# A change to a kernel

A Trainium2 kernel in raw Bass. Each change is traced through the code before it is run; then its result is given, and at the end why.

## The inputs

From the reference program:

~~~python
D_MODEL = 1024
BATCH = 1
SEQ = 512
DEPTH = 1
DEC_BATCH = 1
DEC_SEQ = 1024
PAST_LEN = 128
H_RET = 8
DK_RET = 64
DV_RET = 64
RET_CHUNK = 128
H_MLA = 4
MLA_Q_RANK = 256
MLA_KV_RANK = 128
MLA_NOPE = 128
MLA_ROPE = 64
MLA_V = 128
Q_BLOCK = 128
ROPE_BASE = 10000.0
D_MIX = H_RET * DV_RET + H_MLA * MLA_V
D_IN = 2 * H_RET * DK_RET + 2 * H_RET * DV_RET + MLA_Q_RANK + MLA_KV_RANK + MLA_ROPE
N_GROUPS = 4
EXPERTS_PER_GROUP = 8
N_EXPERTS = N_GROUPS * EXPERTS_PER_GROUP
TOP_K = 2
D_EXPERT = 512
MOE_BLOCK = 128
EPS = 1e-6
kernel_name = 'hymba_retnet_mla_hmoe_encoder'
_drawn_inputs = setup_inputs
def setup_inputs(seed: int = 0) -> dict:
    key = jax.random.key(seed)
    ks = jax.random.split(key, 20)
    f32 = jnp.float32
    nrm = lambda k, shape, scale: jax.random.normal(k, shape, f32) * scale
    base_decay = -(5.0 + jnp.arange(H_RET, dtype=f32)) * math.log(2.0)
    return {
        'x_prompt': nrm(ks[0], (BATCH, SEQ, D_MODEL), 1.0),
        'x_sample': nrm(ks[1], (DEC_BATCH, DEC_SEQ, D_MODEL), 1.0),
        'g_mix': 1.0 + nrm(ks[2], (DEPTH, D_MODEL), 0.01),
        'w_in': nrm(ks[3], (DEPTH, D_MODEL, D_IN), D_MODEL ** -0.5),
        'ret_log_decay': base_decay[None, None, :] + nrm(ks[4], (DEPTH, 2, H_RET), 0.1),
        'ret_gn_g': 1.0 + nrm(ks[5], (DEPTH, H_RET * DV_RET), 0.01),
        'mla_q_norm_g': 1.0 + nrm(ks[6], (DEPTH, MLA_Q_RANK), 0.01),
        'w_q_up': nrm(ks[7], (DEPTH, MLA_Q_RANK, H_MLA * (MLA_NOPE + MLA_ROPE)), MLA_Q_RANK ** -0.5),
        'mla_kv_norm_g': 1.0 + nrm(ks[8], (DEPTH, MLA_KV_RANK), 0.01),
        'w_kv_up': nrm(ks[9], (DEPTH, MLA_KV_RANK, H_MLA * (MLA_NOPE + MLA_V)), MLA_KV_RANK ** -0.5),
        'w_out': nrm(ks[10], (DEPTH, D_MIX, D_MODEL), D_MIX ** -0.5),
        'g_ffn': 1.0 + nrm(ks[11], (DEPTH, D_MODEL), 0.01),
        'w_router_group': nrm(ks[12], (DEPTH, D_MODEL, N_GROUPS), D_MODEL ** -0.5),
        'w_router_expert': nrm(ks[13], (DEPTH, D_MODEL, N_EXPERTS), D_MODEL ** -0.5),
        'w_exp_gate': nrm(ks[14], (DEPTH, N_EXPERTS, D_MODEL, D_EXPERT), D_MODEL ** -0.5),
        'w_exp_up': nrm(ks[15], (DEPTH, N_EXPERTS, D_MODEL, D_EXPERT), D_MODEL ** -0.5),
        'w_exp_down': nrm(ks[16], (DEPTH, N_EXPERTS, D_EXPERT, D_MODEL), D_EXPERT ** -0.5),
        'g_final': 1.0 + nrm(ks[17], (D_MODEL,), 0.01),
    }
def setup_inputs(seed=0):
    import zlib
    import numpy as np
    out = dict(_drawn_inputs(seed))
    spreads = {}
    factors = {'g_mix': 3.03,
     'ret_gn_g': 5.763,
     'mla_q_norm_g': 8.0,
     'mla_kv_norm_g': 7.256,
     'g_ffn': 3.097,
     'g_final': 5.744}
    for name, (base, spread) in spreads.items():
        noise = np.random.default_rng([zlib.crc32(name.encode()), seed]).standard_normal(out[name].shape)
        drawn = base * np.exp(spread * noise) if base else spread * noise
        out[name] = __import__('jax').numpy.asarray(drawn.astype(out[name].dtype))
    for name, factor in factors.items():
        out[name] = (out[name] * factor).astype(out[name].dtype)
    return out
~~~

## The kernel

This version passes the check below. Parts that the changes do not touch are left out, as marked.

~~~python
from contextlib import ExitStack
import numpy as np
import concourse.bass as bass
from concourse import mybir
F32 = mybir.dt.float32
F32R = mybir.dt.float32r
BF16 = mybir.dt.bfloat16
I32 = mybir.dt.int32
U32 = mybir.dt.uint32
ALU = mybir.AluOpType
ACT = mybir.ActivationFunctionType
AX = mybir.AxisListType
P = 128
# ... lines 14 to 16 left out
TILES = 12
TOK = TILES * P
HR, DR = 8, 64
# ... lines 20 to 27 left out
class Steps:
    def __init__(self, eng, sem, per):
        self.eng, self.sem, self.per, self.base, self.n = eng, sem, per, 0, 0
    def begin(self, i):
        self.base, self.n = i * self.per, 0
    def end(self):
        assert self.n == self.per, (self.n, self.per)
    def done(self, ins):
        ins.then_inc(self.sem, 1)
        self.n += 1
    def settle(self):
        self.eng.wait_ge(self.sem, self.base + self.n)
    def chain(self, ins):
        self.done(ins)
        self.settle()
def pairs(eng, tiles, body):
    for half in (0, 1):
        body(0, half, False)
    with eng.Fori(1, tiles // 2 - 1) as r:
        for half in (0, 1):
            body(r, half, False)
    for half in (0, 1):
        body(tiles // 2 - 1, half, half == 1)
def settle_waits(eng, tick):
    eng.sem_inc(tick, 1)
# ... lines 53 to 57 left out
    sems = []
# ... lines 59 to 63 left out
def phase_sem(nc, sems, name):
    sems.append(nc.alloc_semaphore(name))
    return sems[-1]
def phase_project(nc, x_all, w_in, g_mix, g_q, g_kv, rope, ident_d, log_decay, gn_g, dist_d, index_d, span_d, mid, mixT):
    with ExitStack() as ctx:
        def sb(name, shape, dt=F32):
            return ctx.enter_context(nc.sbuf_tensor("a_" + name, shape, dt))
        sems = phase_sems(nc, ctx)
        def sem(name):
            return phase_sem(nc, sems, "a_" + name)
        N = TILES
        NST = 6
# ... lines 76 to 79 left out
        late = sb("late", [P, NST, 512])
# ... lines 81 to 92 left out
        index, rate, wk = sb("index", [P, 4]), sb("rate", [P, 2, HR]), sb("wk", [P, 2, HR])
# ... lines 94 to 101 left out
        gate = [late[:, i] for i in range(2)]
# ... lines 103 to 121 left out
        s_raw, s_raw2 = ([sem(f"{n}{i}") for i in range(NST)] for n in ("raw", "raw2_"))
        s_whi, s_wlo = sem("whi"), sem("wlo")
        s_x = [sem("x0"), sem("x1")]
        s_xt, s_hi, s_lo = sem("xt"), sem("hi"), sem("lo")
# ... lines 126 to 128 left out
        s_own, s_ownev, s_scan, s_zero = sem("own"), sem("ownev"), sem("scan"), sem("zero")
# ... lines 130 to 154 left out
        block = ctx.enter_context(nc.Block())
        @block.sync
        def _(sp):
# ... lines 158 to 163 left out
            def load_w(m):
                k, cols, _, _, raw = piece(m)
# ... lines 166 to 219 left out
        def _(pool):
            nc.gpsimd.memset(eps[:], EPS).then_inc(s_eps, 1)
            w_v = w_in.rearrange("(p k) n -> p k n", k=KD)
            for m in range(2 * KD, 5 * KD):
                k, cols, _, _, raw = piece(m)
# ... lines 225 to 248 left out
        def _(pe):
# ... lines 250 to 403 left out
        def _(act):
# ... lines 405 to 408 left out
            def split_w(m):
                k, _, hi, _, raw = piece(m)
# ... lines 411 to 563 left out
        def _(dve):
# ... lines 565 to 570 left out
            def split_w(m):
                k, _, hi, lo, raw = piece(m)
# ... lines 573 to 623 left out
            def scan(t, part):
# ... lines 625 to 627 left out
                for i in due:
                    _, rows, a, b = scan_steps[i]
# ... lines 630 to 785 left out
def phase_latent(nc, mid, w_cat, w_out, rope, ident_d, mixT, w_fold):
    SCALE = float(NOPE + ROPE) ** -0.5
    BLK = TILES // 4
    with ExitStack() as ctx:
        def sb(name, shape, dt=F32):
            return ctx.enter_context(nc.sbuf_tensor("c_" + name, shape, dt))
        sems = phase_sems(nc, ctx)
        def sem(name):
            return phase_sem(nc, sems, "c_" + name)
# ... lines 795 to 806 left out
        nmax, total, share = (sb(n, [P, 2]) for n in ("nmax", "total", "share"))
# ... lines 808 to 823 left out
        s_chi, s_clo, s_zero = sem("chi"), sem("clo"), sem("zero")
        s_m, s_mhi, s_mlo = sem("m"), sem("mhi"), sem("mlo")
        s_v, s_vhi, s_vlo = sem("v"), sem("vhi"), sem("vlo")
        s_q, s_qhi, s_qlo = sem("q"), sem("qhi"), sem("qlo")
# ... lines 828 to 830 left out
        s_s, s_peak, s_exp, s_share, s_pn = sem("s"), sem("peak"), sem("exp"), sem("share"), sem("pn")
# ... lines 832 to 846 left out
        block = ctx.enter_context(nc.Block())
        @block.sync
        def _(sp):
# ... lines 850 to 873 left out
        def _(pe):
# ... lines 875 to 1010 left out
        def _(act):
# ... lines 1012 to 1132 left out
        def _(dve):
# ... lines 1134 to 1244 left out
            def take_lo(u):
                j = u % 4
                for i, c in enumerate(banks(u)):
                    dve.wait_ge(s_phi, done[u] + i + 1)
                    nc.vector.tensor_tensor(pT3_lo[:, 4 * i:4 * i + 4, j * P:(j + 1) * P],
                                            pt[:, c * 512:(c + 1) * 512].rearrange("p (k i) -> p k i", k=4),
                                            pT3_hi[:, 4 * i:4 * i + 4, j * P:(j + 1) * P].bitcast(F32),
                                            ALU.subtract).then_inc(s_plo, 1)
# ... lines 1253 to 1261 left out
NE, NG, EPG = 32, 4, 8
FE = 512
ROWS = TILES * P
MORE = 2 * ROWS // (P + 1)
AHEAD = 5
NBLK = NE + MORE + AHEAD
# ... lines 1268 to 1272 left out
SPLIT_WORDS, PLAIN_WORDS = 27648, 25536
class Map:
    def __init__(self, arena, start):
        self.arena, self.next = arena, start
    def at(self, shape, dt, offset):
        count = 1
# ... lines 1279 to 1289 left out
    def add(self, shape, dt=F32):
        count = 1
# ... lines 1292 to 1296 left out
class Experts:
    def __init__(self, split, plain, sem):
# ... lines 1299 to 1304 left out
        self.raw = place.at([P, 3, 4096], F32, 0)
        self.y_sb = [place.at([P, D], F32, (48 + 4 * i) * KB) for i in range(2)]
        self.xg = [place.at([P, D], F32, (56 + 4 * i) * KB) for i in range(2)]
        self.act_g, self.h_sb = place.at([P, FE], F32, 80 * KB), place.at([P, FE], F32, 82 * KB)
# ... lines 1309 to 1319 stand in the diff
        self.s_raw = [sem(f"raw{j}") for j in range(6)]
# ... lines 1321 to 1327 stand in the diff
        cols = raw_span(j)
        eng.copy(self.w_hi[:, j // 2, cols], self.raw[:, j // 2, cols]).then_inc(self.s_whi[j], 1)
    def lower(self, eng, j, n):
        eng.wait_ge(self.s_whi[j], n + 1)
        cols = raw_span(j)
# ... lines 1333 to 1345 stand in the diff
        x2, h_sb = place.at([P, 2, D], F32, 48 * KB), place.at([P, 2, D], F32, 56 * KB)
        mx, xr = place.at([P, 2, D], F32, 64 * KB), place.at([P, 2, D], F32, 72 * KB)
        hT = place.at([P, D], F32, 80 * KB)
# ... lines 1349 to 1352 left out
        route = sb([P, 2 * NE + 2 * P])
        e_id, e_grp = route[:, 0:NE], route[:, NE:2 * NE]
        before, ones = route[:, 2 * NE:2 * NE + P], route[:, 2 * NE + P:]
# ... lines 1356 to 1359 left out
        g8, g8max, e8 = sb([P, 8]), sb([P, 8]), sb([P, 8])
        g8i, e8i = sb([P, 8], U32), sb([P, 8], U32)
        gf, ef = sb([P, 1]), sb([P, 2])
        mask, pen, lem = sb([P, NE]), sb([P, NE]), sb([P, NE])
        hot = sb([P, 3, NE])
        seen = sb([P, NE])
        prod = sb([P, NE])
# ... lines 1367 to 1375 stand in the diff
        po = [acc[:, 1024 * i:1024 * (i + 1)] for i in range(2)]
        pt = acc[:, 2048:3072]
        pr, pp = acc[:, 3072:3584], acc[:, 3584:4096]
        s_const, s_init, s_zero = sem("const"), sem("init"), sem("zero")
        s_raw = [sem(f"raw{i}") for i in range(3)]
        s_whi, s_wlo = sem("whi"), sem("wlo")
        s_in, s_xr = ([sem(f"{n}{i}") for i in range(2)] for n in ("in", "xr"))
        s_mhi, s_mlo, s_po, s_x2, s_sq, s_root, s_rstd, s_h = (
            sem(n) for n in ("mhi", "mlo", "po", "x2", "sq", "root", "rstd", "h"))
# ... lines 1385 to 1393 stand in the diff
            sp.dma_start(route[:], route_d).then_inc(s_const, 16)
            sp.dma_start(g_row[:], g_ffn.partition_broadcast(P)).then_inc(s_const, 16)
            sp.dma_start(w_r[:, :, 0:NG], w_rg.rearrange("(p k) e -> p k e", k=KD)).then_inc(s_const, 16)
            sp.dma_start(w_r[:, :, NG:], w_re.rearrange("(p k) e -> p k e", k=KD)).then_inc(s_const, 16)
            sp.dma_start(blocks[:].rearrange("p a n -> p (a n)"), blocks_d).then_inc(s_const, 16)
# ... lines 1399 to 1406 left out
            def tile(r, half, last):
# ... lines 1408 to 1418 left out
                if isinstance(r, int) and t in (1, TILES - 2):
                    sp.wait_ge(s_wlo, KD)
                    for j in range(3) if t == 1 else range(3, 6):
                        sp.dma_start(raw[:, j // 2, raw_span(j)],
                                     w_exp[j // 2][0][:, raw_span(j)]).then_inc(ex.s_raw[j], 16)
            pairs(sp, TILES, tile)
        @block.gpsimd
        def _(pool):
            nc.gpsimd.memset(eps[:], EPS).then_inc(s_init, 1)
# ... lines 1428 to 1438 stand in the diff
            pool.dma_start(table.rearrange("(p n) a -> p (n a)", p=P), empty[:]).then_inc(s_tab[1], 16)
            pool.wait_ge(s_tab[1], 16)
            def tile(r, half, last):
                t = 2 * r + half
                pool.wait_ge(s_x2, t + 1)
                settle_waits(pool, s_tick)
                pool.dma_start(x_mid[t], x2[:, half, :]).then_inc(s_keep[half], 16)
                pool.wait_ge(s_h, t + 1)
                settle_waits(pool, s_tick)
                pool.dma_start(h_rows[t], h_sb[:, half, :]).then_inc(s_keep[half], 16)
                if not (isinstance(t, int) and t == 0):
                    enter(t - 1, 1 - half)
            def enter(t, half):
                pool.wait_ge(s_spot, t + 1)
                settle_waits(pool, s_tick)
                for c in range(2):
                    pool.indirect_dma_start(out=table, out_offset=bass.IndirectOffsetOnAxis(
                        ap=spot_i[:, half, c:c + 1], axis=0), in_=entry[:, half, c, :],
                        in_offset=None).then_inc(s_tab[half], 16)
# ... lines 1458 to 1463 left out
        def _(pe):
            pe.wait_ge(s_const, 96)
            def project(t, half):
                pe.wait_ge(s_mlo, t + 1)
                pe.wait_ge(s_x2, t - 1 if not isinstance(t, int) else max(0, t - 1))
# ... lines 1469 to 1482 left out
            def tile(r, half, last):
# ... lines 1484 to 1486 left out
                pe.wait_ge(s_h, t + 1)
# ... lines 1488 to 1504 left out
            pe.matmul(pp[:, 0:NE], ones, seen[:], start=True, stop=True).then_inc(s_count, 1)
        @block.scalar
        def _(act):
            def split(t, r, half):
                act.wait_ge(s_in[half], 16 * (r + 1))
                act.wait_ge(s_po, t - 1 if not isinstance(t, int) else max(0, t - 1))
# ... lines 1511 to 1516 left out
            act.wait_ge(s_init, 1)
            def tile(r, half, last):
# ... lines 1519 to 1526 left out
                if last:
                    act.wait_ge(s_po, TILES)
                    ex.upper(nc.scalar, 0, 0)
                for b in range(2):
# ... lines 1531 to 1542 stand in the diff
            nc.vector.memset(g8[:], -NEVER)
            nc.vector.memset(seen[:], 0.0)
            dve.wait_ge(s_init, 3)
            dve.wait_ge(s_tab[1], 16)
            def split(t, half):
                dve.wait_ge(s_mhi, t + 1)
                nc.vector.tensor_tensor(mT_lo[:, half, :], mx[:, half, :], mT_hi[:, half, :].bitcast(F32),
                                        ALU.subtract).then_inc(s_mlo, 1)
            split(0, 0)
            for k in range(KD):
                dve.wait_ge(s_whi, k + 1)
                nc.vector.tensor_tensor(w_lo[:, k, :], stage[:, k % 3, :], w_hi[:, k, :].bitcast(F32),
# ... lines 1555 to 1561 stand in the diff
                for c in range(2):
                    nc.vector.tensor_tensor(pen[:] if c else prod[:], hot[:, c, :], pp[:, 0:NE], ALU.mult)
                queue_steps.chain(nc.vector.tensor_tensor(seen[:], seen[:], hot[:, 2, :], ALU.add))
# ... lines 1565 to 1577 stand in the diff
                t = 2 * r + half
                steps.begin(t)
# ... lines 1580 to 1582 left out
                nc.vector.tensor_tensor(x2[:, half, :], po[half], xr[:, half, :], ALU.add).then_inc(s_x2, 1)
                dve.wait_ge(s_root, t + 1)
                nc.vector.reciprocal(rstd[:], root[:]).then_inc(s_rstd, 1)
                dve.wait_ge(s_rstd, t + 1)
                nc.vector.scalar_tensor_tensor(out=h_sb[:, half, :], in0=x2[:, half, :], scalar=rstd[:, 0:1],
                                               in1=g_row[:], op0=ALU.mult, op1=ALU.mult).then_inc(s_h, 1)
                if not (isinstance(r, int) and r == TILES // 2 - 1):
                    split(t + 2, half)
                if last:
                    dve.wait_ge(s_x2, TILES)
                    ex.lower(nc.vector, 0, 0)
                if not (isinstance(t, int) and t == 0):
                    queue(t - 1, 1 - half, not (isinstance(t, int) and t == 1))
# ... lines 1596 to 1602 stand in the diff
                settle_waits(dve, s_tock)
                steps.chain(nc.vector.max_index(g8i[:], g8max[:], g8[:]))
                steps.chain(nc.vector.tensor_copy(gf[:], g8i[:, 0:1]))
                steps.chain(nc.vector.tensor_scalar(mask[:], e_grp, gf[:, 0:1], None, ALU.is_equal))
                nc.vector.tensor_tensor(lem[:], pr[:, NG:NG + NE], mask[:], ALU.mult).then_inc(s_rev, 1)
                dve.wait_ge(s_rev, t + 1)
                steps.chain(nc.vector.tensor_scalar(pen[:], mask[:], 1.0, NEVER, ALU.subtract, ALU.mult))
                steps.chain(nc.vector.tensor_tensor(lem[:], lem[:], pen[:], ALU.add))
                settle_waits(dve, s_tock)
# ... lines 1612 to 1643 stand in the diff
            tail.chain(nc.vector.tensor_scalar(many_i[:], pp[:, 0:NE], 1.0, 1.0, ALU.max, ALU.subtract))
            tail.chain(nc.vector.tensor_scalar(many_i[:], many_i[:], 7, None, ALU.logical_shift_right))
# ... lines 1646 to 1651 left out
            tail.chain(nc.vector.tensor_tensor(uses[:], upto[:], many[:].unsqueeze(1).broadcast_to(shape), ALU.mult))
            nc.vector.tensor_reduce(gone[:], uses[:], AX.X, ALU.add)
# ... lines 1654 to 1676 stand in the diff
        blocks, n_pairs = ex.blocks, ex.n_pairs
        x_sum = [raw[:, t // 4, (t % 4) * D:(t % 4 + 1) * D] for t in range(TILES)]
        junk = act_g[:].bitcast(BF16)
        py, px = acc[:, 0:1024], acc[:, 2048:3072]
        pg, pu, ph = acc[:, 1024:1536], acc[:, 1536:2048], acc[:, 3072:3584]
# ... lines 1682 to 1690 stand in the diff
        s_eps = sem("eps")
        s_xmid = [sem(f"xmid{j}") for j in range(6)]
        s_sq, s_root, s_rstd, s_out, s_kept = (sem(n) for n in ("sq", "root", "rstd", "out", "kept"))
        span = raw_span
        def pair_count(eng):
            return eng.value_load(n_pairs[0:1, 0:1], min_val=NE // 2, max_val=(NE + MORE + 1) // 2)
        def each_block(eng, body):
            for half in range(2):
                body(0, half)
            eng.wait_ge(ex.s_pairs, 1)
            with eng.Fori(1, pair_count(eng)) as r:
                for half in range(2):
                    body(r, half)
        @block.sync
        def _(sp):
            sp.wait_ge(s_normed, TILES)
            sp.dma_start(g_row[:], g_final.partition_broadcast(P)).then_inc(s_const, 16)
            def load(n, e, pieces):
                for j in pieces:
                    sp.wait_ge(s_wlo[j], n)
                    sp.dma_start(raw[:, j // 2, span(j)], w_exp[j // 2][e][:, span(j)]).then_inc(s_raw[j], 16)
            def expert(n):
                return n if isinstance(n, int) else sp.value_load(blocks[0:1, 0, bass.ds(n, 1)], min_val=0,
                                                                  max_val=NE - 1)
            def step(r, half):
                n = 2 * r + half
                if isinstance(r, int):
                    if n:
                        load(n, n, range(4))
                else:
                    load(n, expert(n), range(4))
                    load(n - 1, expert(n - 1), (4, 5))
            each_block(sp, step)
            last = sp.value_load(n_pairs[0:1, 1:2], min_val=0, max_val=(NE + MORE + 1) // 2)
            load(2 * last + 1, expert(2 * last + 1), (4, 5))
            pairs_done = pair_count(sp)
            for half in range(2):
                sp.wait_ge(s_store[half], 16 * pairs_done)
            for j in range(6):
                sp.dma_start(raw[:, j // 2, span(j)].rearrange("p (t n) -> p t n", t=2),
                             x_mid[2 * j:2 * j + 2].rearrange("t p n -> p t n")).then_inc(s_xmid[j], 16)
            for t in range(TILES):
                sp.wait_ge(s_out, t + 1)
                sp.dma_start(out[t], x_sum[t]).then_inc(s_kept, 16)
            sp.wait_ge(s_kept, 16 * TILES)
# ... lines 1736 to 1800 stand in the diff
                for j in range(4):
                    k = 4 * b + j
                    ins = pe.transpose(px[:, k * P:(k + 1) * P], xg[half][:, k:D:KD], ident[:])
                ins.then_inc(s_xt, 1)
# ... lines 1805 to 1812 left out
            def give_out(n, ks):
                if 0 in ks:
                    pe.wait_ge(s_hlo, n + 1)
                    pe.wait_ge(s_ya, n)
                    pe.wait_ge(s_yd, n)
# ... lines 1818 to 1825 left out
            def turn_hidden(n):
                pe.wait_ge(s_h, n + 1)
# ... lines 1828 to 1831 left out
            pe.wait_ge(s_xg[0], 16)
            transpose_rows(0, 0)
            transpose_rows(1, 0)
            def step(r, half):
                n = 2 * r + half
                pe.wait_ge(s_xlo, 2 * (n + 1))
                pe.wait_ge(s_h, n)
                take_in(0, pg, n).then_inc(s_gate, 1)
                take_in(1, pu, n).then_inc(s_up, 1)
                pe.wait_ge(s_xg[1 - half], 16 * (r + half + 1))
                transpose_rows(0, 1 - half)
                transpose_rows(1, 1 - half)
                if isinstance(r, int) and n == 0:
                    turn_hidden(0)
                else:
                    give_out(n - 1, (0, 1))
                    turn_hidden(n)
                    give_out(n - 1, (2, 3)).then_inc(s_y, 1)
            each_block(pe, step)
            last = pe.value_load(n_pairs[0:1, 1:2], min_val=0, max_val=(NE + MORE + 1) // 2)
            give_out(2 * last + 1, range(KF)).then_inc(s_y, 1)
        @block.scalar
        def _(act):
            def split(j, n):
                ex.upper(nc.scalar, j, n)
            def rows_hi(n):
                for b in range(2):
                    act.wait_ge(s_xt, 2 * n + b + 1)
# ... lines 1860 to 1866 stand in the diff
            def late(n, first):
                split(4, n)
# ... lines 1869 to 1873 left out
            def step(r, half):
                n = 2 * r + half
                again = not (isinstance(r, int) and n == 0)
                if again:
                    split(0, n)
                    split(1, n)
                rows_hi(n)
                if again:
                    split(2, n)
                    split(3, n)
                if isinstance(r, int):
                    if n:
                        late(0, True)
                else:
                    take_y(n - 2, r - 1, half)
                    late(n - 1, False)
                act.wait_ge(s_gate, n + 1)
                nc.scalar.activation(act_g[:], pg[:], ACT.Silu).then_inc(s_silu, 1)
            each_block(act, step)
            last = act.value_load(n_pairs[0:1, 1:2], min_val=0, max_val=(NE + MORE + 1) // 2)
# ... lines 1894 to 1906 left out
        def _(dve):
            def split(j, n):
                ex.lower(nc.vector, j, n)
            def rows_lo(n):
                for b in range(2):
                    cols = slice(b * 512, (b + 1) * 512)
                    dve.wait_ge(s_xhi, 2 * n + b + 1)
                    nc.vector.tensor_tensor(xT_lo[:, cols], px[:, cols], xT_hi[:, cols].bitcast(F32),
# ... lines 1915 to 1921 stand in the diff
            nc.vector.memset(eps[:], EPS).then_inc(s_eps, 1)
            def hidden(n):
                dve.wait_ge(s_silu, n + 1)
                dve.wait_ge(s_up, n + 1)
                nc.vector.tensor_tensor(h_sb[:], act_g[:], pu[:], ALU.mult).then_inc(s_h, 1)
            def late(n):
                dve.wait_ge(s_hhi, n + 1)
                nc.vector.tensor_tensor(hT_lo[:], ph[:], hT_hi[:].bitcast(F32), ALU.subtract).then_inc(s_hlo, 1)
                split(4, n)
                split(5, n)
            def step(r, half):
                n = 2 * r + half
                again = not (isinstance(r, int) and n == 0)
                if again:
                    split(0, n)
                    split(1, n)
                    hidden(n - 1)
                rows_lo(n)
                if again:
                    split(2, n)
                    split(3, n)
                else:
                    count_blocks(dve)
                if isinstance(r, int):
                    if n:
                        late(0)
                else:
                    take_y(n - 2, r - 1, half)
                    late(n - 1)
            each_block(dve, step)
            last = dve.value_load(n_pairs[0:1, 1:2], min_val=0, max_val=(NE + MORE + 1) // 2)
# ... lines 1953 to 1957 left out
            for t in range(TILES):
                one = slice(t, t + 1)
                dve.wait_ge(s_root, t + 1)
                nc.vector.reciprocal(rstd[:, one], root[:, one]).then_inc(s_rstd, 1)
# ... lines 1962 to 1964 left out
def tables():
# ... lines 1966 to 1972 left out
    return {
# ... lines 1974 to 1977 left out
        "spans": np.concatenate([np.broadcast_to(-(n + 1), (DR, P)), np.broadcast_to(-(P - n), (DR, P))],
                                0).astype(np.float32),
# ... lines 1980 to 1987 stand in the diff
           "w_gate": "w_exp_gate", "w_up": "w_exp_up", "w_down": "w_exp_down"}
def latent_weights(w_q_up, w_kv_up):
# ... lines 1990 to 1995 left out
def build(nc, d, out):
    def scratch(name, shape, dt=F32):
        return nc.dram_tensor("s_" + name, shape, dt, kind="Internal").ap()
    mid = scratch("mid", (TILES, P, M_W))
    mixT = scratch("mixT", (TILES, P, D))
# ... lines 2001 to 2007 stand in the diff
        phase_project(nc, d["x"], d["w_in"], d["g_mix"], d["g_q"], d["g_kv"], d["rope"], d["ident"], d["log_decay"],
                      d["gn_g"], d["dist"], d["index"], d["spans"], mid, mixT)
        phase_latent(nc, mid, d["w_cat"], d["w_out"], d["rope"], d["ident"], mixT, w_fold)
        w_exp = [d[n].rearrange("e (p k) n -> e p (k n)", p=P) for n in ("w_gate", "w_up", "w_down")]
        sems = phase_sems(nc, ctx)
        split = ctx.enter_context(nc.sbuf_tensor("split", [P, SPLIT_WORDS], F32R))
        plain = ctx.enter_context(nc.sbuf_tensor("plain", [P, PLAIN_WORDS], F32))
# ... lines 2015 to 2026 stand in the diff
    nc = _bacc.Bacc("TRN2", target_bir_lowering=False, num_devices=1)
    x = np.concatenate([np.asarray(inputs["x_prompt"])[0], np.asarray(inputs["x_sample"])[0]], 0)
# ... lines 2029 to 2040 left out
~~~

## The check

Each version is built for the chip and then run in the instruction-level simulator with its race detector on. The run must end, and the outputs must be finite and agree with the reference within bounds. A version can fail by a data race, a semaphore race, a deadlock, NaN or inf, wrong values, a read of memory that it has not written, or a refusal by the build. The simulator fills memory that was never written with NaN and refuses most reads of bytes that still belong to an earlier tile.

## Change 1, to the kernel above

~~~diff
--- before.py
+++ after.py
@@ -1309,11 +1309,11 @@
         sb = place.add
         self.ident = sb([P, P])
         self.g_row, self.eps = sb([P, D]), sb([P, 1])
-        self.who = [sb([P, 2], I32) for i in range(2)]
-        self.code = [sb([P, 2], I32) for i in range(2)]
-        self.gate = [sb([P, 1]) for i in range(2)]
+        self.lists = sb([P, NE, 2], I32)
+        self.late = [sb([P, 2], I32) for _ in range(2)]
+        self.code = [sb([P, 1], I32) for _ in range(2)]
+        self.gate = [sb([P, 1]) for _ in range(2)]
         self.ssq, self.root, self.rstd = sb([P, TILES]), sb([P, TILES]), sb([P, TILES])
-        self.gates = sb([P, TILES, 2])
         self.blocks = sb([1, 2, NBLK], I32)
         self.n_pairs = sb([1, 2], I32)
         self.end = place.next
@@ -1321,7 +1321,7 @@
         self.s_whi = [sem(f"whi{j}") for j in range(6)]
         self.s_wlo = [sem(f"wlo{j}") for j in range(6)]
         self.s_gate, self.s_up, self.s_y = sem("gate"), sem("up"), sem("y")
-        self.s_tabled, self.s_shares, self.s_pairs = sem("tabled"), sem("shares"), sem("pairs")
+        self.s_pairs = sem("pairs")
     def upper(self, eng, j, n):
         eng.wait_ge(self.s_raw[j], 16 * (n + 1))
         eng.wait_ge((self.s_gate, self.s_up, self.s_y)[j // 2], n)
@@ -1333,13 +1333,13 @@
         eng.tensor_tensor(self.w_lo[:, j // 2, cols], self.raw[:, j // 2, cols],
                           self.w_hi[:, j // 2, cols].bitcast(F32), ALU.subtract).then_inc(self.s_wlo[j], 1)
 def phase_mix(nc, block, sems, split, plain, acc, ex, mixT, x_all, w_out, w_fold, g_ffn, w_rg, w_re, ident_d, route_d, blocks_d, x_mid,
-              h_rows, table, s_tick, s_tock, w_exp, shares):
+              h_rows, table, s_tick, s_tock, w_exp):
     with ExitStack() as ctx:
         def sem(name):
             return phase_sem(nc, sems, "d_" + name)
         halves, place = Map(split, 0), Map(plain, ex.end)
         sb = place.add
-        gates, blocks, n_pairs, raw = ex.gates, ex.blocks, ex.n_pairs, ex.raw
+        blocks, n_pairs, raw = ex.blocks, ex.n_pairs, ex.raw
         w_hi, w_lo = halves.at([P, KD, D], F32R, 0), halves.at([P, KD, D], F32R, 32 * KB)
         mT_hi, mT_lo = halves.at([P, 2, D], F32R, 64 * KB), halves.at([P, 2, D], F32R, 72 * KB)
         stage = place.at([P, 3, D], F32, 0)
@@ -1367,9 +1367,9 @@
         place_, spot = sb([P, 2]), sb([P, 2])
         spot_i = sb([P, 2, 2], I32)
         entry = sb([P, 2, 2, 2], I32)
-        glog, elog = sb([P, TILES, NG]), sb([P, TILES, 2])
-        gm, gz, ge, gd, gr = (sb([P, TILES]) for _ in range(5))
-        gx = sb([P, TILES, NG])
+        entry_share = entry.bitcast(F32)
+        odds, part = sb([P, NG + 1]), sb([P, NG + 1])
+        share = sb([P, 2])
         many_i, many, incl = sb([P, NE], I32), sb([P, NE]), sb([P, NE])
         step_no = sb([P, MORE + AHEAD])
         who, gone, base = (sb([P, MORE + AHEAD]) for _ in range(3))
@@ -1385,9 +1385,8 @@
         s_ht, s_htev, s_r, s_rev, s_hot, s_pp, s_spot = (sem(n) for n in ("ht", "htev", "r", "rev", "hot", "pp", "spot"))
         s_keep = [sem("keep0"), sem("keep1")]
         s_tab = [sem("tab0"), sem("tab1")]
-        s_gates = sem("gates")
         s_steps = sem("steps")
-        s_d, s_q, s_gexp, s_count, s_g = sem("d"), sem("q"), sem("gexp"), sem("count"), sem("g")
+        s_d, s_q, s_odds, s_part, s_count = sem("d"), sem("q"), sem("odds"), sem("part"), sem("count")
         @block.sync
         def _(sp):
             sp.dma_start(ident[:], ident_d).then_inc(s_const, 16)
@@ -1428,11 +1427,10 @@
             spare = empty[:].rearrange("p (m n a) -> p m n a", n=P, a=2)
             nc.gpsimd.iota(spare[:, :, :, 0], pattern=[[0, ROWS * NE // P // P], [1, P]], base=ROWS,
                            channel_multiplier=0)
-            nc.gpsimd.iota(spare[:, :, :, 1], pattern=[[0, ROWS * NE // P // P], [1, P]], base=2 * ROWS,
+            nc.gpsimd.iota(spare[:, :, :, 1], pattern=[[0, ROWS * NE // P // P], [0, P]], base=0,
                            channel_multiplier=0).then_inc(s_zero, 1)
-            nc.gpsimd.iota(entry[:, :, :, 0], pattern=[[-P, 2], [0, 2]], base=0, channel_multiplier=1)
-            nc.gpsimd.iota(entry[:, :, :, 1], pattern=[[-2 * P, 2], [1, 2]], base=0,
-                           channel_multiplier=2).then_inc(s_init, 1)
+            nc.gpsimd.iota(entry[:, :, :, 0], pattern=[[-P, 2], [0, 2]], base=0,
+                           channel_multiplier=1).then_inc(s_init, 1)
             nc.gpsimd.iota(step_no[:], pattern=[[1, MORE + AHEAD]], base=0, channel_multiplier=0,
                            allow_small_or_imprecise_dtypes=True).then_inc(s_init, 1)
             pool.wait_ge(s_zero, 1)
@@ -1531,12 +1529,12 @@
                     act.wait_ge(s_ht, 2 * t + b + 1)
                     act.wait_ge(s_r, t)
                     nc.scalar.copy(hT[:, b * 512:(b + 1) * 512], pt[:, b * 512:(b + 1) * 512]).then_inc(s_htev, 1)
+                if last:
+                    for j in range(1, 4):
+                        ex.upper(nc.scalar, j, 0)
+                act.wait_ge(s_odds, t + 1)
+                nc.scalar.activation(part[:], odds[:], ACT.Exp).then_inc(s_part, 1)
             pairs(act, TILES, tile)
-            for j in range(1, 4):
-                ex.upper(nc.scalar, j, 0)
-            act.wait_ge(s_gexp, 1)
-            nc.scalar.activation(gx[:], gx[:], ACT.Exp).then_inc(s_g, 1)
-            nc.scalar.activation(gd[:], gd[:], ACT.Exp).then_inc(s_g, 1)
         @block.vector
         def _(dve):
             dve.wait_ge(s_const, 96)
@@ -1555,7 +1553,7 @@
                                         ALU.subtract).then_inc(s_wlo, 1)
             split(1, 1)
             steps = Steps(dve, s_d, 11)
-            queue_steps = Steps(dve, s_q, 4)
+            queue_steps = Steps(dve, s_q, 6)
             def queue(t, half, again):
                 queue_steps.begin(t)
                 dve.wait_ge(s_pp, t + 1)
@@ -1565,13 +1563,19 @@
                 for c in range(2):
                     ins = nc.vector.tensor_reduce(place_[:, c:c + 1], pen[:] if c else prod[:], AX.X, ALU.add)
                 queue_steps.chain(ins)
-                queue_steps.chain(nc.vector.scalar_tensor_tensor(out=spot[:], in0=ef[:], scalar=float(ROWS),
-                                                                 in1=place_[:], op0=ALU.mult, op1=ALU.add))
+                queue_steps.chain(nc.vector.scalar_tensor_tensor(out=spot[:], in0=place_[:], scalar=float(NE),
+                                                                 in1=ef[:], op0=ALU.mult, op1=ALU.add))
+                dve.wait_ge(s_part, t + 1)
+                queue_steps.chain(nc.vector.tensor_reduce(share[:, 0:1], part[:, 0:NG], AX.X, ALU.add))
+                queue_steps.chain(nc.vector.scalar_tensor_tensor(out=share[:, 1:2], in0=part[:, NG:], scalar=1.0,
+                                                                 in1=share[:, 0:1], op0=ALU.add, op1=ALU.mult))
                 dve.wait_ge(s_tab[half], 16 * t)
                 if again:
                     nc.vector.tensor_scalar(entry[:, half, :, 0], entry[:, half, :, 0], float(2 * P), None, ALU.add)
-                    nc.vector.tensor_scalar(entry[:, half, :, 1], entry[:, half, :, 1], float(4 * P), None, ALU.add)
+                nc.vector.reciprocal(entry_share[:, half, 0, 1:2], share[:, 1:2])
                 queue_steps.chain(nc.vector.tensor_copy(spot_i[:, half, :], spot[:]))
+                nc.vector.tensor_tensor(entry_share[:, half, 1, 1:2], entry_share[:, half, 0, 1:2], part[:, NG:],
+                                        ALU.mult)
                 nc.vector.tensor_copy(pen[:, 0:1], spot[:, 0:1]).then_inc(s_spot, 1)
                 queue_steps.end()
             def tile(r, half, last):
@@ -1596,7 +1600,6 @@
                 if last:
                     ex.lower(nc.vector, 1, 0)
                 dve.wait_ge(s_r, t + 1)
-                nc.vector.tensor_copy(glog[:, t, :], pr[:, 0:NG])
                 steps.chain(nc.vector.tensor_copy(g8[:, 0:NG], pr[:, 0:NG]))
                 settle_waits(dve, s_tock)
                 steps.chain(nc.vector.max(g8max[:], g8[:]))
@@ -1612,32 +1615,20 @@
                 steps.chain(nc.vector.max(e8[:], lem[:]))
                 settle_waits(dve, s_tock)
                 steps.chain(nc.vector.max_index(e8i[:], e8[:], lem[:]))
-                nc.vector.tensor_copy(elog[:, t, :], e8[:, 0:2])
                 steps.chain(nc.vector.tensor_copy(ef[:], e8i[:, 0:2]))
                 for c in range(2):
                     ins = nc.vector.tensor_scalar(hot[:, c, :], e_id, ef[:, c:c + 1], None, ALU.is_equal)
                 steps.chain(ins)
                 nc.vector.tensor_tensor(hot[:, 2, :], hot[:, 0, :], hot[:, 1, :], ALU.add).then_inc(s_hot, 1)
+                nc.vector.tensor_scalar(odds[:, 0:NG], g8[:, 0:NG], g8max[:, 0:1], None, ALU.subtract)
+                nc.vector.tensor_tensor(odds[:, NG:], e8[:, 1:2], e8[:, 0:1], ALU.subtract).then_inc(s_odds, 1)
                 steps.end()
             pairs(dve, TILES, tile)
             queue(TILES - 1, 1, True)
-            tail = Steps(dve, s_gexp, 0)
             dve.wait_ge(s_spot, TILES)
             nc.vector.tensor_copy(prod[:, 0:1], spot[:, 0:1]).then_inc(s_spot, 1)
             ex.lower(nc.vector, 2, 0)
             ex.lower(nc.vector, 3, 0)
-            nc.vector.tensor_reduce(gm[:], glog[:], AX.X, ALU.max).then_inc(s_zero, 1)
-            dve.wait_ge(s_zero, 2)
-            nc.vector.tensor_tensor(gx[:], glog[:], gm[:].unsqueeze(2).broadcast_to([P, TILES, NG]), ALU.subtract)
-            nc.vector.tensor_tensor(gd[:], elog[:, :, 1], elog[:, :, 0], ALU.subtract).then_inc(s_gexp, 1)
-            dve.wait_ge(s_g, 2)
-            tail.n = 1
-            nc.vector.tensor_reduce(gz[:], gx[:], AX.X, ALU.add)
-            tail.chain(nc.vector.tensor_scalar(ge[:], gd[:], 1.0, None, ALU.add))
-            tail.chain(nc.vector.tensor_tensor(ge[:], ge[:], gz[:], ALU.mult))
-            tail.chain(nc.vector.reciprocal(gr[:], ge[:]))
-            nc.vector.tensor_copy(gates[:, :, 0], gr[:])
-            nc.vector.tensor_tensor(gates[:, :, 1], gr[:], gd[:], ALU.mult).then_inc(s_gates, 1)
         def count_blocks(dve):
             tail = Steps(dve, s_steps, 0)
             dve.wait_ge(s_count, 1)
@@ -1654,23 +1645,20 @@
             tail.chain(nc.vector.tensor_scalar(who[:], who[:], float(NE - 1), None, ALU.min))
             tail.chain(nc.vector.tensor_tensor(base[:], step_no[:], gone[:], ALU.subtract))
             tail.chain(nc.vector.tensor_scalar(base[:], base[:], 1.0, float(P), ALU.add, ALU.mult))
-            tail.chain(nc.vector.scalar_tensor_tensor(out=base[:], in0=who[:], scalar=float(ROWS), in1=base[:],
-                                                      op0=ALU.mult, op1=ALU.add))
             nc.vector.tensor_copy(blocks[:, 0, NE:], who[0:1, :])
-            nc.vector.tensor_scalar(blocks[:, 1, NE:], base[0:1, :], float(NE * ROWS - P), None, ALU.min)
+            nc.vector.tensor_scalar(blocks[:, 1, NE:], base[0:1, :], float(ROWS - P), None, ALU.min)
             tail.chain(nc.vector.tensor_scalar(many_i[:, 0:1], incl[:, NE - 1:NE], float(NE + 1), None, ALU.add))
             tail.chain(nc.vector.tensor_scalar(many_i[:, 0:1], many_i[:, 0:1], 1, None, ALU.logical_shift_right))
             nc.vector.tensor_copy(n_pairs[:, 0:1], many_i[0:1, 0:1])
             nc.vector.tensor_scalar(n_pairs[:, 1:2], many_i[0:1, 0:1], -1.0, None, ALU.add).then_inc(ex.s_pairs, 1)
-        return s_h, s_gates, count_blocks
-def phase_experts(nc, block, sems, split, plain, acc, ex, w_exp, h_rows, table, shares, s_tick, x_mid, g_final, out, gates, s_normed, s_gates,
-                  count_blocks):
+        return s_h, count_blocks
+def phase_experts(nc, block, sems, split, plain, acc, ex, w_exp, h_rows, table, s_tick, x_mid, g_final, out, s_normed, count_blocks):
     KF = FE // P
     with ExitStack() as ctx:
         def sem(name):
             return phase_sem(nc, sems, "e_" + name)
         ident, w_hi, w_lo, raw = ex.ident, ex.w_hi, ex.w_lo, ex.raw
-        who, code, xg, y_sb, gate = ex.who, ex.code, ex.xg, ex.y_sb, ex.gate
+        lists, late, code, xg, y_sb, gate = ex.lists, ex.late, ex.code, ex.xg, ex.y_sb, ex.gate
         xT_hi, xT_lo, act_g, h_sb = ex.xT_hi, ex.xT_lo, ex.act_g, ex.h_sb
         hT_hi, hT_lo, g_row, eps = ex.hT_hi, ex.hT_lo, ex.g_row, ex.eps
         ssq, root, rstd = ex.ssq, ex.root, ex.rstd
@@ -1682,9 +1670,8 @@
         s_const = sem("const")
         s_raw, s_whi, s_wlo = ex.s_raw, ex.s_whi, ex.s_wlo
         s_xt, s_xhi, s_xlo = sem("xt"), sem("xhi"), sem("xlo")
-        s_who, s_xg, s_code, s_share, s_store = ([sem(f"{n}{i}") for i in range(2)]
-                                                 for n in ("who", "xg", "code", "share", "store"))
-        s_clear = sem("clear")
+        s_lists, s_copied = sem("lists"), sem("copied")
+        s_late, s_xg, s_store = ([sem(f"{n}{i}") for i in range(2)] for n in ("late", "xg", "store"))
         s_gate, s_up, s_y = ex.s_gate, ex.s_up, ex.s_y
         s_silu, s_h, s_ht, s_hhi, s_hlo = (sem(n) for n in ("silu", "h", "ht", "hhi", "hlo"))
         s_ya, s_yd = sem("ya"), sem("yd")
@@ -1736,65 +1723,68 @@
         @block.gpsimd
         def _(pool):
             x_rows = x_mid.rearrange("t p n -> (t p) n")
-            def start_of(n):
-                if isinstance(n, int):
-                    return n * ROWS
-                return pool.value_load(blocks[0:1, 1, bass.ds(n, 1)], min_val=0, max_val=NE * ROWS - P)
-            def list_rows(half, base):
-                pool.dma_start(who[half][:], table[bass.ds(base, P), :]).then_inc(s_who[half], 16)
-            def gather_rows(r, half):
-                pool.wait_ge(s_who[half], 16 * (r + 1))
-                settle_waits(pool, s_tick)
+            by_place = table.rearrange("(r x) a -> r (x a)", x=NE)
+            def gather_rows(half, index):
                 pool.indirect_dma_start(out=xg[half][:], out_offset=None, in_=h_rows,
-                                        in_offset=bass.IndirectOffsetOnAxis(ap=who[half][:, 0:1], axis=0),
+                                        in_offset=bass.IndirectOffsetOnAxis(ap=index, axis=0),
                                         bounds_check=ROWS - 1, oob_is_err=False).then_inc(s_xg[half], 16)
-            def gather_shares(r, half):
-                pool.wait_ge(s_code[half], 16 * (r + 1))
-                settle_waits(pool, s_tick)
-                pool.indirect_dma_start(out=gate[half][:], out_offset=None, in_=shares,
-                                        in_offset=bass.IndirectOffsetOnAxis(ap=code[half][:, 1:2], axis=0),
-                                        bounds_check=2 * ROWS - 1, oob_is_err=False).then_inc(s_share[half], 16)
-            def add_rows(n, half):
+            def add_rows(n, half, index):
                 pool.wait_ge(s_ya, n + 1)
                 pool.wait_ge(s_yd, n + 1)
                 settle_waits(pool, s_tick)
-                pool.indirect_dma_start(out=x_rows, out_offset=bass.IndirectOffsetOnAxis(ap=code[half][:, 0:1], axis=0),
+                pool.indirect_dma_start(out=x_rows, out_offset=bass.IndirectOffsetOnAxis(ap=index, axis=0),
                                         in_=y_sb[half][:], in_offset=None, bounds_check=ROWS - 1,
                                         oob_is_err=False, compute_op=ALU.add).then_inc(s_store[half], 16)
-            for n in range(2):
-                list_rows(n, start_of(n))
+            def list_late(half, n):
+                row = pool.value_load(blocks[0:1, 1, bass.ds(n, 1)], min_val=0, max_val=ROWS - P)
+                e = pool.value_load(blocks[0:1, 0, bass.ds(n, 1)], min_val=0, max_val=NE - 1)
+                pool.dma_start(late[half][:], by_place[bass.ds(row, P), bass.ds(2 * e, 2)]).then_inc(s_late[half], 16)
+            pool.dma_start(lists.rearrange("p e a -> p (e a)"), by_place[0:P, :]).then_inc(s_lists, 16)
+            pool.wait_ge(s_lists, 16)
+            settle_waits(pool, s_tick)
             for half in range(2):
-                gather_rows(0, half)
-            pool.wait_ge(s_xg[0], 16)
-            list_rows(0, start_of(2))
-            for half in range(2):
-                ins = nc.gpsimd.memset(gate[half][:], 0.0)
-            ins.then_inc(s_clear, 1)
-            pool.wait_ge(s_clear, 1)
-            pool.wait_ge(s_gates, 1)
-            settle_waits(pool, s_tick)
-            pool.dma_start(shares[0:2 * ROWS, :].rearrange("(t p c) a -> p t (c a)", p=P, c=2),
-                           gates[:]).then_inc(ex.s_shares, 16)
-            pool.wait_ge(ex.s_shares, 16)
-            def step(r, half):
-                n = 2 * r + half
+                gather_rows(half, lists[:, half, 0:1])
+            for n in range(NE - 2):
+                half = n % 2
+                if n >= 2:
+                    pool.wait_ge(s_ya, n - 1)
+                    pool.wait_ge(s_yd, n - 1)
+                nc.gpsimd.tensor_copy(gate[half], lists[:, n, 1:2].bitcast(F32)).then_inc(s_copied, 1)
                 pool.wait_ge(s_xt, 2 * n + 2)
-                gather_rows(r + 1, half)
-                pool.wait_ge(s_xg[1 - half], 16 * (r + half + 1))
-                list_rows(1 - half, start_of(n + 3))
-                pool.wait_ge(s_store[half], 16 * r)
                 settle_waits(pool, s_tick)
-                pool.dma_start(code[half][:], table[bass.ds(start_of(n), P), :]).then_inc(s_code[half], 16)
-                gather_shares(r, half)
-                if isinstance(r, int):
-                    if half:
-                        add_rows(0, 0)
-                else:
-                    add_rows(n - 1, 1 - half)
-            each_block(pool, step)
+                if n + 2 < NE - 2:
+                    gather_rows(half, lists[:, n + 2, 0:1])
+                else:
+                    pool.wait_ge(ex.s_pairs, 1)
+                    list_late(half, n + 2)
+                    pool.wait_ge(s_late[half], 16)
+                    settle_waits(pool, s_tick)
+                    gather_rows(half, late[half][:, 0:1])
+                if n >= 2:
+                    pool.wait_ge(s_store[half], 16 * (n // 2))
+                if n:
+                    add_rows(n - 1, 1 - half, lists[:, n - 1, 0:1])
+            nc.gpsimd.tensor_copy(code[1], lists[:, NE - 3, 0:1]).then_inc(s_copied, 1)
+            with pool.Fori(NE // 2 - 1, pair_count(pool)) as r:
+                for half in range(2):
+                    n = 2 * r + half
+                    pool.wait_ge(s_store[half], 16 * r)
+                    pool.wait_ge(s_ya, n - 1)
+                    pool.wait_ge(s_yd, n - 1)
+                    settle_waits(pool, s_tick)
+                    nc.gpsimd.tensor_copy(code[half], late[half][:, 0:1])
+                    nc.gpsimd.tensor_copy(gate[half], late[half][:, 1:2].bitcast(F32)).then_inc(s_copied, 1)
+                    pool.wait_ge(s_copied, n + 2)
+                    pool.wait_ge(s_xg[half], 16 * (r + 1))
+                    list_late(half, n + 2)
+                    pool.wait_ge(s_late[half], 16 * (r - NE // 2 + 3))
+                    pool.wait_ge(s_xt, 2 * n + 2)
+                    settle_waits(pool, s_tick)
+                    gather_rows(half, late[half][:, 0:1])
+                    add_rows(n - 1, 1 - half, code[1 - half])
             last = pool.value_load(n_pairs[0:1, 1:2], min_val=0, max_val=(NE + MORE + 1) // 2)
             pool.wait_ge(s_store[0], 16 * last + 16)
-            add_rows(2 * last + 1, 1)
+            add_rows(2 * last + 1, 1, code[1])
         @block.tensor
         def _(pe):
             def transpose_rows(b, half):
@@ -1860,7 +1850,7 @@
                     nc.scalar.copy(xT_hi[:, b * 512:(b + 1) * 512], px[:, b * 512:(b + 1) * 512]).then_inc(s_xhi, 1)
             def take_y(n, r, half):
                 act.wait_ge(s_y, n + 1)
-                act.wait_ge(s_share[half], 16 * (r + 1))
+                act.wait_ge(s_copied, n + 1)
                 act.wait_ge(s_store[half], 16 * r)
                 nc.scalar.activation(y_sb[half][:, 0:512], py[:, 0:512], ACT.Copy,
                                      scale=gate[half][:, 0:1]).then_inc(s_ya, 1)
@@ -1915,7 +1905,7 @@
                                             ALU.subtract).then_inc(s_xlo, 1)
             def take_y(n, r, half):
                 dve.wait_ge(s_y, n + 1)
-                dve.wait_ge(s_share[half], 16 * (r + 1))
+                dve.wait_ge(s_copied, n + 1)
                 dve.wait_ge(s_store[half], 16 * r)
                 nc.vector.tensor_scalar(y_sb[half][:, 512:1024], py[:, 512:1024], gate[half][:, 0:1], None,
                                         ALU.mult).then_inc(s_yd, 1)
@@ -1980,8 +1970,7 @@
         "route": np.concatenate([np.broadcast_to(np.arange(NE), (P, NE)),
                                  np.broadcast_to(np.arange(NE) // EPG, (P, NE)),
                                  (j < i), np.ones((P, P))], 1).astype(np.float32),
-        "blocks": np.concatenate([np.arange(NE), np.zeros(MORE + AHEAD), np.arange(NE) * ROWS,
-                                  np.zeros(MORE + AHEAD)])[None, :].astype(np.int32),
+        "blocks": np.concatenate([np.arange(NE), np.zeros(MORE + AHEAD), np.zeros(NBLK)])[None, :].astype(np.int32),
     }
 WEIGHTS = {"g_mix": "g_mix", "w_in": "w_in", "log_decay": "ret_log_decay", "gn_g": "ret_gn_g",
            "g_q": "mla_q_norm_g", "g_kv": "mla_kv_norm_g", "w_out": "w_out", "g_ffn": "g_ffn", "w_rg": "w_router_group", "w_re": "w_router_expert",
@@ -2001,7 +1990,6 @@
     w_fold = scratch("w_fold", (HM, P, D))
     x_mid = scratch("x_mid", (TILES, P, D))
     h_rows = scratch("h_rows", (ROWS, D))
-    shares = scratch("shares", (2 * ROWS, 1))
     table = scratch("table", (NE * ROWS, 2), I32)
     with ExitStack() as ctx:
         s_tick, s_tock = (ctx.enter_context(nc.semaphore(n)) for n in ("tick", "tock"))
@@ -2015,12 +2003,11 @@
         ex = Experts(split, plain, lambda name: phase_sem(nc, sems, "e_" + name))
         acc = ctx.enter_context(nc.psum_tensor("acc", [P, 4096], F32))
         block = ctx.enter_context(nc.Block())
-        s_normed, s_gates, count_blocks = phase_mix(
+        s_normed, count_blocks = phase_mix(
             nc, block, sems, split, plain, acc, ex, mixT, d["x"], d["w_out"], w_fold, d["g_ffn"], d["w_rg"], d["w_re"], d["ident"],
-            d["route"], d["blocks"], x_mid, h_rows.rearrange("(t p) n -> t p n", p=P), table, s_tick, s_tock, w_exp,
-            shares)
-        phase_experts(nc, block, sems, split, plain, acc, ex, w_exp, h_rows, table, shares, s_tick, x_mid, d["g_final"], out,
-                      ex.gates, s_normed, s_gates, count_blocks)
+            d["route"], d["blocks"], x_mid, h_rows.rearrange("(t p) n -> t p n", p=P), table, s_tick, s_tock, w_exp)
+        phase_experts(nc, block, sems, split, plain, acc, ex, w_exp, h_rows, table, s_tick, x_mid, d["g_final"], out,
+                      s_normed, count_blocks)
 def kernel(**inputs):
     import concourse.bacc as _bacc
     from concourse.bass_utils import run_bass_kernel_spmd as _run
~~~

### Trace

1. Hunks in order.
 - Experts: `who`, `gates` go; `lists` [P,32,2], `late`, one-column `code` come.
 - Semaphores `tabled`, `shares` go.
 - phase_mix: `glog` to `gx` go; `entry_share`, `odds`, `part`, `share` come, with s_odds and s_part.
 - Pool iotas: spare column 1 is 0, `entry` column 1 is no longer filled.
 - Act: Exp moves into each tile, `ex.upper` 1..3 into the last tile.
 - DVE: queue has 6 steps, spot = place*NE + e, shares go into `entry`; odds are written per tile; tail removed.
 - count_blocks: base no longer holds the expert.
 - Experts' pool stream is rewritten with s_lists, s_late, s_copied; take_y waits on s_copied; the blocks table and DRAM `shares` change.

2. Space. The Experts fields go from 4+4+2+24 = 34 words to 64+4+2+2 = 72. phase_mix loses 48+24+60+48 = 180 words and gains 12. The growth is 38 words in one map and a loss in the other, so no limit is approached.

3. Table layout. The place is below 1536, so spot = place*32+e stays below 49152. `by_place` row r, columns 2e..2e+1, is exactly that entry. `lists` takes places 0..127 of all experts. base = (step-gone+1)*128, capped at 1408, and `list_late` reads [row..row+127, 2e..2e+1]. The largest 2e+2 is 64. Unfilled entries hold row ≥ 1536, which the bounds check drops, and share bits 0, which are 0.0. Consistent.

4. Are the shares right and ordered? odds = g-gmax and e2-e1; part = their exps. share1 = (1+part[NG])*sum(part[0:NG]), its reciprocal is the first share, and times part[NG] is the second. This matches the removed formula. The chains in queue are seen, place_, spot, sum, product, spot_i: six, as declared. The reciprocal precedes the spot_i chain, which settles before the multiply reads it. The entry write precedes the copy that increments s_spot, on the strict FIFO DVE queue.

5. part and odds reuse. Act overwrites part for t+1 only after s_odds t+2, which DVE raises after queue(t) has read part. DVE overwrites odds after queue(t) waited `s_part, t + 1`. For t=0, tile 0 raises s_odds 1, Act writes part, and queue(0) in tile 1 reads it. For the last tile, queue(11) comes after `pairs` and waits 12. Does the last tile cycle? Act does upper 1..3 before waiting on s_odds 12; DVE's lower(1,0) needs s_whi[1], which comes without odds. No cycle.

6. Entry reuse: `s_tab[half], 16 * t`. Half 0 before t=2 has 32 increments; half 1 before t=3 has 16+32 = 48. Both are exact. The row column for half 1 starts at -128 and gets +256 for t=1, giving 128. The s_init total is still 3 (eps, entry, step_no).

7. Pool static loop, n=0..29. n=0: copy gate[0], s_copied=1, wait s_xt 2, gather block 2. n=1: copy gate[1], s_copied=2, gather 3, add_rows(0). n=2: wait s_ya, s_yd 1 (take_y(0) is finished with gate[0]), copy, s_copied=3, wait s_store[0] 16, add_rows(1). n=28: s_pairs, list_late(0,30), s_late[0] 16, gather 30. n=29: the same for 31, add_rows(28). The accumulates are serial. take_y(n) with `s_copied, n + 1` matches exactly here: take_y(29) needs 30, and the copy for 29 makes 30.

8. Deadlock in that loop? add_rows(n-1) needs take_y(n-1), done in step n+1 of Act and DVE. That needs PE step n's give_out and the transposes of n+1, whose gather was issued in pool trip n-1. Closed.

9. After the loop, `tensor_copy(code[1], lists[:, NE - 3, 0:1]).then_inc(s_copied, 1)` makes s_copied 31. The next trip, n=30, copies gate[0] and makes 32; n=31 makes 33. So from here the gate copy of block n is increment n+2, and the pool's own wait is indeed n+2. But take_y still says `wait_ge(s_copied, n + 1)`. For n=30 that is 31, which the code[1] copy meets before gate[0] is written. Is block 30 ordered by something else?

10. take_y(30) also needs s_y 31, given by PE step 31 in `give_out(n - 1, (2, 3))`. Before it, PE step 31 (r=15, half=1) waits `s_xg[0]` at 16*17, the gather of block 32. The pool issues that gather in trip 30, after `pool.wait_ge(s_copied, n + 2)` = 32. So gate copy 30 → gather 32 → PE → s_y → take_y(30). The same chain holds for every block n from 30 on that is followed by a PE step n+1.

11. The final block L = 2*last+1 has no PE step L+1. Its give_out stands after the loop and waits s_hlo at L+1, and s_ya and s_yd at L, which are take_y(L-1). PE's last xg wait, in step L, is 16*(last+2) on s_xg[0]: the gather of L+1, issued in trip L-1. The gather of L+2, issued in trip L after gate copy L, is waited for by no PE line. take_y(L)'s `s_copied` wait is L+1, met by gate copy L-1. Its `s_store[1], 16 * last` is met by add_rows(L-2), issued in trip L-1. With last=15, L=31: s_copied 32 is the gate[0] copy for 30, while gate[1] for 31 is increment 33.

12. Could another path close it? Apart from s_tick, which no line waits for, trip L produces only s_copied L+2, s_late[1], s_xg[1] of L+2 and s_store[0] of L-1. take_y(L-1) waits s_store[0] at 16*last, which trip L-2 supplies. SP waits on s_store only after the loads that the blocks need. Act and DVE wait for nothing trip L produces before reading gate[1]. The tails at 1894-1906 and 1953-1957 are left out, but they are unchanged, and they cannot name s_copied except through take_y. The removed `s_share[half], 16 * (r + 1)` was exact for this block. So gate[1] is written by Pool and read by Act and DVE unordered.

13. Remaining pool places. The late[half] overwrite in trip n waits s_copied n+2 and s_xg[half] 16*(r+1), both readers. s_late at r=15 is 32, the second load. code[half] is rewritten after s_store[half] 16*r, covering add_rows(n-2). The largest block index is 2*27+1+2 = 57, below NBLK 60. The Pool copies touch only SBUF, on each core's own partitions.

14. Weighing. The layout, shares, accumulate order and slot reuse all hold. The one gap is gate[1] of the last block: the s_copied count is one ahead after the extra increment, and the gather chain that covers earlier blocks ends at the last. In time the pool copy normally comes well before the read, so values would be right, but a detector that goes by ordering should report it. The forecast is a data race on gate[1].

Verdict before the run: it fails with a data race (chance of passing: 30 in 100).

### Result

The version failed with a data race.

~~~text
RaceCondition: Single-core race (core 0)
READ(plain) without proper synchronization with prior op WRITE(plain) which is Pool instruction #222, but this READ is only synchronized with Pool instructions through #217.
Prior Instruction I-10017 :  PL TensorCopy out=[dt.float32@plain_set+22768:[[25536, 128], [1, 1]]] in=[dt.float32@plain_set+22737:[[25536, 128], [1, 1]]]  update:S[e_copied]++1
Current Instruction I-10738 : ACT Activation wait:S[e_store1]>=R[Activation_tmp_10718] out=[dt.float32@plain_set+13312:[[25536, 128], [1, 512]]] in=[dt.float32@acc_set:[[4096, 128], [1, 512]], 0, dt.float32@plain_set+22768:[[25536, 128], [1, 1]], 0] func=ActivationFunctionType.Copy  update:S[e_ya]++1
~~~

## Trying a fix

Steps 9 and 11 found it. Activation's `e_store1` wait marks half 1; 22768 is `gate[1]`, likely copied from `late[1]` at 22737 by Pool #222, beyond #217. The increment on the `code[1]` copy must go; Pool's own wait becomes `n + 1`, making every `take_y` count exact.

~~~diff
--- before.py
+++ after.py
@@ -1765,5 +1765,5 @@
                 if n:
                     add_rows(n - 1, 1 - half, lists[:, n - 1, 0:1])
-            nc.gpsimd.tensor_copy(code[1], lists[:, NE - 3, 0:1]).then_inc(s_copied, 1)
+            nc.gpsimd.tensor_copy(code[1], lists[:, NE - 3, 0:1])
             with pool.Fori(NE // 2 - 1, pair_count(pool)) as r:
                 for half in range(2):
@@ -1775,5 +1775,5 @@
                     nc.gpsimd.tensor_copy(code[half], late[half][:, 0:1])
                     nc.gpsimd.tensor_copy(gate[half], late[half][:, 1:2].bitcast(F32)).then_inc(s_copied, 1)
-                    pool.wait_ge(s_copied, n + 2)
+                    pool.wait_ge(s_copied, n + 1)
                     pool.wait_ge(s_xg[half], 16 * (r + 1))
                     list_late(half, n + 2)
~~~

Gate copy n is now increment n+1 for all n, so both `take_y` readers, the last block included, wait for their own copy. The risk is the unannounced `code[1]` copy: `add_rows(29)` follows the wait for gate copy 30, which the same partitions' Pool queue completes later, as for `code[half]`. A count of 31 in trip 30 is reachable. A fault hidden in the final tails remains possible but seems unlikely. Chance of passing: 84 in 100.

The patched version passed the check.

The run confirms that counting every gate copy as increment n+1 removes the race, and no second fault showed; the patched version was not run on a chip. The patch cures the fault. The `code[1]` copy's own increment goes, the Pool's own wait becomes `n + 1`, and the gate copy of block 30, whose increment that wait counts, covers the `code[1]` copy, being later in the Pool's queue. ScalarE and VectorE both wait in `take_y`, so both are mended. The two hunks were not tested apart.

## Why change 1 failed

The rule comes from the message and the code: a read must be ordered after the write it takes its value from, and a wait for a count gives that order only when the count cannot be met without that write's increment, or another one ordered after the write. Without that, something else must order the read, as step 10's chain does for the earlier blocks. Before the change, `take_y` waited `s_share[half], 16 * (r + 1)`, raised only by gathers into that half's gate, so the last block needed no later PE step. Engines are independent on the chip too, by the Trainium skill's overview, so a late Pool copy would scale the last block by an old share. How likely that is was not run.

The trace in hindsight. The forecast of a data race on `gate[1]` was right. Steps 9 to 11 decide it, and they hold.

Step 2's "growth is 38 words" assumes unpadded slots in the left-out `Map.add`. The message's 22768 and 22737 lie 31 words apart, which fits 8-word slots (`late[1]` column 1 to `gate[1]`); growth is then likely 40, with the conclusion unchanged.

Steps 11 and 12 rest partly on left-out tails, where `take_y` of the last block must be called; the result supports them for the ScalarE. The message does not name the VectorE twin, whose printed wait is the same.

To carry over. When an extra increment is put on a semaphore whose consumers wait by block number, recount every consumer, and check the last block separately, where the next step's chain that covered the others is missing.
